# A change to a kernel

A Trainium2 kernel in Tile for eight cores. Each change is traced through the code before it is run; then its result is given, and at the end why.

## The inputs

From the reference program:

~~~python
D_MODEL = 2048
BATCH = 1
SEQ = 256
DEPTH = 1
N_MEM = 256
D_MIX = D_MODEL
D_CONV = 3 * D_MIX // 8
D_POOL = 3 * D_MIX // 8
D_XATT = D_MIX // 4
CONV_HEAD_DIM = 128
CONV_HEADS = D_CONV // CONV_HEAD_DIM
CONV_WIDTH = 3
POOL_WINDOWS = (2, 4, 8, 16)
POOL_GROUPS = len(POOL_WINDOWS)
POOL_GROUP_DIM = D_POOL // POOL_GROUPS
XATT_HEADS = 4
XATT_HEAD_DIM = D_XATT // XATT_HEADS
D_FF = ((8 * D_MODEL // 3 + 255) // 256) * 256
FFN_CONV_WIDTH = 3
D_IN = 3 * D_CONV + D_POOL + D_XATT
EPS = 1e-6
kernel_name = "hybrid_conv_pool_memxattn_block"
_drawn_inputs = setup_float32
def setup_float32(seed: int = 0) -> dict:
    key = jax.random.key(0)
    ks = jax.random.split(key, 18)
    f32 = jnp.float32
    nrm = lambda k, shape, scale: (jax.random.normal(k, shape, f32) * scale)
    gain = lambda k, shape: 1.0 + 0.05 * jax.random.normal(k, shape, f32)
    L = DEPTH
    return {
        "x": jax.random.normal(ks[0], (BATCH, SEQ, D_MODEL), f32),
        "mem": jax.random.normal(ks[1], (BATCH, N_MEM, D_MODEL), f32),
        "g_mix": gain(ks[2], (L, D_MODEL)),
        "g_mem": gain(ks[3], (L, D_MODEL)),
        "w_in": nrm(ks[4], (L, D_MODEL, D_IN), D_MODEL ** -0.5),
        "conv_w": nrm(ks[5], (L, CONV_WIDTH, D_CONV), CONV_WIDTH ** -0.5),
        "pool_w": nrm(ks[6], (L, POOL_GROUPS, POOL_GROUP_DIM, POOL_GROUP_DIM), POOL_GROUP_DIM ** -0.5),
        "pool_scale": gain(ks[7], (L, D_POOL)),
        "w_kv": nrm(ks[8], (L, D_MODEL, 2 * D_XATT), D_MODEL ** -0.5),
        "w_out": nrm(ks[9], (L, D_MIX, D_MODEL), D_MIX ** -0.5),
        "g_ffn": gain(ks[10], (L, D_MODEL)),
        "w_up": nrm(ks[11], (L, D_MODEL, 2 * D_FF), D_MODEL ** -0.5),
        "ffn_conv_w": nrm(ks[12], (L, FFN_CONV_WIDTH, 2 * D_FF), FFN_CONV_WIDTH ** -0.5),
        "ffn_conv_b": nrm(ks[13], (L, 2 * D_FF), 0.01),
        "w_down": nrm(ks[14], (L, D_FF, D_MODEL), D_FF ** -0.5),
        "g_final": gain(ks[15], (D_MODEL,)),
    }
def setup_float32(seed=0):
    import zlib
    import numpy as np
    out = dict(_drawn_inputs(seed))
    spreads = {}
    factors = {'g_mem': 8.0, 'ffn_conv_b': 22.53, 'pool_scale': 7.343, 'g_ffn': 4.476}
    for name, (base, spread) in spreads.items():
        noise = np.random.default_rng([zlib.crc32(name.encode()), seed]).standard_normal(out[name].shape)
        drawn = base * np.exp(spread * noise) if base else spread * noise
        out[name] = __import__('jax').numpy.asarray(drawn.astype(out[name].dtype))
    for name, factor in factors.items():
        out[name] = (out[name] * factor).astype(out[name].dtype)
    return out
def setup_inputs():
    return {k: jnp.asarray(v).astype(jnp.bfloat16) for k, v in setup_float32(0).items()}
~~~

## The kernel

This version passes the check below.

~~~python
import math
import numpy as np
import concourse.bass as bass
from concourse import mybir
from concourse.libnrt import PhysicalAddress, logical_to_physical_core_id, get_dma_mask_from_physical
from concourse.kernels.custom_comms.operand import DstId, remote_transfer
BF = mybir.dt.bfloat16
F32 = mybir.dt.float32
ACTF = mybir.ActivationFunctionType
ALU = mybir.AluOpType
AX = mybir.AxisListType
EPS = 1e-6
S, D, NF = 256, 2048, 704
SCALE = 1.0 / math.sqrt(128.0)
WINDOWS = (2, 4, 8, 16)
def input_shard_spec():
    q = ("core_b", "hbm")
    c8 = ("core_b", "hbm", "core_a")
    r8 = ("core_a", "core_b", "hbm")
    return {
        "x": (None, None, q),
        "mem": (None, None, q),
        "w_in": (None, q, None),
        "w_kv": (None, q, None),
        "w_out": (None, None, c8),
        "w_down": (None, None, c8),
        "g_ffn": (None, c8),
        "g_final": (c8,),
        "g_mix": (None, q),
        "g_mem": (None, q),
        "conv_w": (None, None, r8),
        "pool_scale": (None, r8),
        "pool_w": (None, ("core_a", "core_b"), None, "hbm"),
    }
def _pool_consts():
    p = np.zeros((4, 256, 256), np.float32)
    for g, k in enumerate(WINDOWS):
        for t in range(256):
            lo = max(0, t - k + 1)
            p[g, lo:t + 1, t] = 1.0 / (t + 1 - lo)
            p[g, t, t] -= 1.0
    return np.concatenate([p[:, :128, :], p[:, 128:, 128:]], axis=2)
def _np_bf16(a):
    import ml_dtypes
    return a.astype(ml_dtypes.bfloat16)
def kernel(tc, ins, outs):
    nc = tc.nc
    out = outs[0]
    ident_d = nc.inline_tensor(_np_bf16(np.eye(128, dtype=np.float32)))
    pool_d = nc.inline_tensor(_np_bf16(_pool_consts()))
    SEMS = 18
    pid = nc.sync.partition_id()
    qa = pid // 4
    with tc.sbuf_pool(name="sb", bufs=1) as sb, tc.psum_pool(name="ps", bufs=8) as pp:
        def t(shape, dt=BF, name=None):
            return sb.tile(shape, dt, name=name)
        def ps(shape, dt=F32):
            return pp.tile(shape, dt, tag="ps", name="ps")
        sa_cm = tc.sbuf_pool(name="sa", bufs=1)
        sa = sa_cm.__enter__()
        def ta(shape, dt=BF, name=None):
            return sa.tile(shape, dt, name=name)
        rKV = t([128, 4, 516], name="rKV")
        rQ = t([128, 4, 134], name="rQ")
        rCV = t([128, 4, 576], name="rCV")
        rPV = t([128, 4, 384], name="rPV")
        eATT = t([128, 8, 128], name="eATT")
        eCV = t([96, 8, 256], name="eCV")
        ePL = t([96, 8, 256], name="ePL")
        eX = [t([128, 8, 256], name=f"eX{c}") for c in range(2)]
        eSQ = t([8, 256], F32, name="eSQ")
        eA = [t([128 if i < 5 else 64, 8, 256], name=f"eA{i}") for i in range(6)]
        eO = [t([128, 8, 258], name=f"eO{i}") for i in range(2)]
        sKV = t([128, 2, 516], name="sKV")
        sQ = t([128, 4, 134], name="sQ")
        sCV = t([128, 4, 576], name="sCV")
        sPV = t([128, 2, 384], name="sPV")
        shared = [rKV, rQ, rCV, rPV, eATT, eCV, ePL, *eX, eSQ, *eA, *eO]
        SP = nc.sync
        gates = {}
        def gate(name, *dmas):
            gates.setdefault(name, []).extend(dmas)
        def release(name, inst):
            for d in gates.pop(name):
                tc.add_manual_dep(d.ins, inst.ins.name, mybir.DependencyInfo(
                    mybir.DependencyClass.Sync, mybir.DependencyReason.DATA), reason="gate")
        ident = t([128, 128], name="ident")
        nc.scalar.dma_start(out=ident[:], in_=ident_d[:, :])
        memt = ta([128, 2, 512], name="memt")
        SP.dma_start(out=memt[:], in_=ins["mem"][0].rearrange("(t p) d -> p t d", p=128))
        xt = ta([128, 2, 512], name="xt")
        nc.scalar.dma_start(out=xt[:], in_=ins["x"][0].rearrange("(t p) d -> p t d", p=128))
        wkv = ta([128, 4, 512], name="wkv")
        kvd = ins["w_kv"][0].rearrange("(k p) f -> p k f", p=128)
        SP.dma_start(out=wkv[:, :, 0:256], in_=kvd[:, :, bass.ds(qa * 256, 256)])
        SP.dma_start(out=wkv[:, :, 256:512], in_=kvd[:, :, bass.ds(qa * 256 + 512, 256)])
        wind = ins["w_in"][0].rearrange("(k p) f -> p k f", p=128)
        wq = ta([128, 4, 256], name="wq")
        SP.dma_start(out=wq[:], in_=wind[:, :, bass.ds(qa * 256 + 3072, 256)])
        wcv = ta([128, 3, 4, 384], name="wcv")
        for i, off in enumerate((768, 1536, 0)):
            SP.dma_start(out=wcv[:, i], in_=wind[:, :, bass.ds(qa * 384 + off, 384)])
        wpv = ta([128, 4, 384], name="wpv")
        SP.dma_start(out=wpv[:], in_=wind[:, :, bass.ds(qa * 384 + 2304, 384)])
        vA = t([14, 128], name="vA")
        nc.vector.memset(vA[:], 0.0)
        r4 = lambda ap: ap[0].rearrange("(k p) -> k p", p=128)
        PQ = nc.gpsimd
        PQ.dma_start(out=vA[0:4, :], in_=r4(ins["g_mem"]))
        PQ.dma_start(out=vA[4:8, :], in_=r4(ins["g_mix"]))
        PQ.dma_start(out=vA[8:10, :], in_=r4(ins["g_ffn"]))
        PQ.dma_start(out=vA[10:13, 0:96], in_=ins["conv_w"][0])
        PQ.dma_start(out=vA[13:14, 0:96], in_=ins["pool_scale"][:, :])
        pcst = t([128, 384], name="pcst")
        pcd = pool_d[:, :, :].rearrange("g p f -> p g f")
        SP.dma_start(out=pcst[:].unsqueeze(1), in_=pcd[:, bass.ds(pid // 2, 1), :])
        pw = t([96, 2, 96], name="pw")
        SP.dma_start(out=pw[:], in_=ins["pool_w"][0, 0].rearrange("(k p) f -> p k f", p=96))
        xown = t([128, 2, 256], name="xown")
        SP.dma_start(out=xown[:], in_=ins["x"][0].rearrange("(t p) d -> p t d", p=128)[:, :, bass.ds(qa * 256, 256)])
        wo96 = t([96, 16, 256], name="wo96")
        wo128 = t([128, 4, 256], name="wo128")
        for lo in (0, 8):
            gate("wo", SP.dma_start(out=wo96[:, lo:lo + 8], in_=ins["w_out"][0, 96 * lo:96 * lo + 768].rearrange("(k p) f -> p k f", p=96)))
        gate("wo", SP.dma_start(out=wo128[:], in_=ins["w_out"][0, 1536:2048].rearrange("(k p) f -> p k f", p=128)))
        wup = [t([128, 8, 1408], name=f"wup{c}") for c in range(2)]
        upd = ins["w_up"][0].rearrange("(j a c p) f -> c p a j f", j=4, a=2, c=2, p=128)
        n = 0
        for lo, hi in ((0, 384), (384, 704)):
            for gv in range(2):
                for c in range(2):
                    for a in range(2):
                        d = SP.dma_start(out=wup[c][:, 4 * a:4 * a + 4, gv * 704 + lo:gv * 704 + hi],
                                         in_=upd[c, :, a, :, bass.ds(pid * 704 + gv * 5632 + lo, hi - lo)])
                        gate(f"up{n}", d)
                        n += 1
        vBall = t([48, 128], name="vBall")
        nc.vector.memset(vBall[:], 0.0)
        fcw = ins["ffn_conv_w"][0]
        fcb = ins["ffn_conv_b"][:, :]
        for gv in range(2):
            off = pid * 704 + gv * 5632
            for src, row, w in ((fcw, gv * 18, 3), (fcb, 36 + gv * 6, 1)):
                for k in range(w):
                    SP.dma_start(out=vBall[row + 6 * k:row + 6 * k + 5, :], in_=src[k, bass.ds(off, 640)].rearrange("(k p) -> k p", p=128))
                    SP.dma_start(out=vBall[row + 6 * k + 5:row + 6 * k + 6, 64 * gv:64 * gv + 64], in_=src[k:k + 1, bass.ds(off + 640, 64)])
        gfin = t([128, 256], name="gfin")
        SP.dma_start(out=gfin[:], in_=ins["g_final"][:].unsqueeze(0).broadcast_to([128, 256]))
        wdm = t([128, 8, 5, 256], name="wdm")
        wdt = t([64, 8, 256], name="wdt")
        wdd = ins["w_down"][0].rearrange("(r k) f -> k r f", r=8)
        for i in range(5):
            gate("down", SP.dma_start(out=wdm[:, :, i, :], in_=wdd[128 * i:128 * i + 128]))
        gate("down", SP.dma_start(out=wdt[:], in_=wdd[640:704]))
        wz = t([128, 512], name="wz")
        nc.vector.memset(wz[:], 0.0)
        pwarm = ps([128, 512])
        def warm(k):
            for _ in range(k):
                nc.tensor.matmul(pwarm[:], wz[:, 0:128], wz[:], start=True, stop=True)
        warm(8)
        nc.scalar.preload_act_table_set("natural_log_exp_and_others")
        epsc = t([128, 1], F32, name="epsc")
        nc.vector.memset(epsc[:], EPS)
        ones_b = t([128, 1], name="ones_b")
        nc.vector.memset(ones_b[:], 1.0)
        ones8 = t([8, 128], F32, name="ones8")
        nc.vector.memset(ones8[:], 1.0)
        with tc.collective(replica_groups=[list(range(8))], shared_outs=[b[:] for b in shared], sems=SEMS) as cc:
            sem = iter(cc.sems)
            def quad(dst, src_of):
                s = next(sem)
                for arm in tc.SwitchCoreId([mybir.EngineType.Pool], n=256):
                    lg, node = arm.logical % 128, arm.node_id_4
                    me_r = lg % 8
                    a, j = me_r // 4, me_r % 4
                    me = logical_to_physical_core_id(lg, node, trn_type="TRN2")
                    tr = []
                    for dj in range(4):
                        other = logical_to_physical_core_id(lg - me_r + 4 * a + dj, node, trn_type="TRN2")
                        full = get_dma_mask_from_physical(me, other)
                        mask = 0xF << (4 * dj)
                        assert full & mask == mask, (lg, node, dj, hex(full))
                        pa = PhysicalAddress.from_phys(other)
                        tr.append(remote_transfer(dst_ids=[DstId(rid=pa.rid, pnc=pa.pnc)], dma_engine_mask=mask,
                                                  remote_sem=s.sem, src=src_of(dj), dst=dst[:, j, :]))
                    cc.remote_dma_fused(tr)
                cc.wait_inc(s, 16, acquire=[dst[:]])
            def allg(dst, src, pat="R p f -> S p R f"):
                s = next(sem)
                inc = cc.remote_dma_broadcast_einops(dst, src, remote_sem=s, repeat=pat)
                cc.wait_inc(s, inc, acquire=[dst])
            pv_ = ps([128, 14], BF)
            nc.tensor.transpose(pv_[:], vA[:], ident[0:14, 0:14])
            vecA = t([128, 14], F32, name="vecA")
            nc.vector.tensor_copy(vecA[:], pv_[:])
            sq_junk = t([128, 512], name="sqj")
            def prep(src, gcol, name):
                ss = t([128, 2], F32, name=name + "ss")
                pT = ps([128, 4, 256], BF)
                for tt in range(2):
                    for k in range(4):
                        nc.tensor.transpose(pT[:, k, tt * 128:tt * 128 + 128], src[:, tt, k * 128:k * 128 + 128], ident[:])
                xT = ta([128, 4, 256], name=name + "T")
                for k in range(4):
                    g = vecA[:, gcol + k:gcol + k + 1]
                    if k % 2:
                        nc.scalar.activation(xT[:, k, :], pT[:, k, :], ACTF.Copy, scale=g)
                    else:
                        nc.vector.tensor_scalar_mul(xT[:, k, :], pT[:, k, :], g)
                for tt in range(2):
                    nc.scalar.activation(sq_junk[:], src[:, tt, :], ACTF.Square, accum_out=ss[:, tt:tt + 1])
                return xT, ss
            def hilo(dst, n, src):
                nc.vector.tensor_copy(dst[:, 0:n], src)
                nc.vector.tensor_tensor(dst[:, n:2 * n], src, dst[:, 0:n], ALU.subtract)
            def proj(xT, w, n, tt):
                p = ps([128, n])
                for k in range(4):
                    nc.tensor.matmul(p[:], xT[:, k, tt * 128:tt * 128 + 128], w[:, k, :], start=k == 0, stop=k == 3)
                return p
            memT, ssm = prep(memt, 0, "mem")
            for tt in range(2):
                p = proj(memT, wkv, 512, tt)
                for h in range(2):
                    o = sKV[:, h, 0:512].rearrange("p (kv t c) -> p kv t c", kv=2, t=2)[:, :, tt, :]
                    i = p[:].rearrange("p (kv h c) -> p kv h c", kv=2, h=2)[:, :, h, :]
                    if h:
                        nc.scalar.copy(o, i)
                    else:
                        nc.vector.tensor_copy(o, i)
            for h in range(2):
                hilo(sKV[:, h, 512:516], 2, ssm[:])
            quad(rKV, lambda dj: sKV[:, dj // 2, :])
            xT, ssx = prep(xt, 4, "x")
            for tt in range(2):
                p = proj(xT, wq, 256, tt)
                for h in range(2):
                    dj = 2 * h + tt
                    if h:
                        nc.scalar.copy(sQ[:, dj, 0:128], p[:, 128 * h:128 * h + 128])
                    else:
                        nc.vector.tensor_copy(sQ[:, dj, 0:128], p[:, 128 * h:128 * h + 128])
                    hilo(sQ[:, dj, 128:132], 2, ssx[:])
                    hilo(sQ[:, dj, 132:134], 1, ssx[:, tt:tt + 1])
            quad(rQ, lambda dj: sQ[:, dj, :])
            for i in range(3):
                for tt in range(2):
                    p = proj(xT, wcv[:, i], 384, tt)
                    o = sCV[:, :, tt * 288 + i * 96:tt * 288 + i * 96 + 96]
                    iv = p[:].rearrange("p (j c) -> p j c", j=4)
                    if tt:
                        nc.scalar.copy(o, iv)
                    else:
                        nc.vector.tensor_copy(o, iv)
            quad(rCV, lambda dj: sCV[:, dj, :])
            for tt in range(2):
                p = proj(xT, wpv, 384, tt)
                o = sPV[:, :, tt * 192:tt * 192 + 192]
                iv = p[:].rearrange("p (h c) -> p h c", h=2)
                if tt:
                    e = nc.scalar.copy(o, iv)
                else:
                    nc.vector.tensor_copy(o, iv)
            release("wo", e)
            release("up0", e)
            quad(rPV, lambda dj: sPV[:, dj // 2, :])
            def rstd_of(aps, name):
                n = sum(ap.shape[2] // 2 for ap in aps)
                r = t([128, n], F32, name=name)
                o = 0
                for ap in aps:
                    m = ap.shape[2] // 2
                    nc.vector.tensor_reduce(r[:, o:o + m], ap.rearrange("p s (h n) -> p n s h", h=2), AX.XY, ALU.add)
                    o += m
                nc.scalar.activation(r[:], r[:], ACTF.Ln, bias=epsc[:], scale=1.0 / D)
                nc.scalar.activation(r[:], r[:], ACTF.Exp, scale=-0.5)
                return r
            rm = rstd_of([rKV[:, :, 512:516]], "rm")
            dm = t([128, 2, 128], name="dm")
            for tt in range(2):
                nc.vector.tensor_scalar_mul(dm[:, tt, :], ident[:], rm[:, tt:tt + 1])
            pk = ps([128, 256])
            for tt in range(2):
                for s in range(4):
                    nc.tensor.matmul(pk[:, tt * 128:tt * 128 + 128], rKV[:, s, tt * 128:tt * 128 + 128], dm[:, tt, :], start=s == 0, stop=s == 3)
            kT = t([128, 256], name="kT")
            nc.scalar.copy(kT[:], pk[:])
            rx = rstd_of([rQ[:, :, 128:132], rQ[:, :, 132:134]], "rx")
            pq = ps([128, 128])
            for s in range(4):
                nc.tensor.matmul(pq[:], rQ[:, s, 0:128], ident[:], start=s == 0, stop=s == 3)
            qT = t([128, 128], name="qT")
            nc.vector.tensor_copy(qT[:], pq[:])
            psc = ps([128, 256])
            nc.tensor.matmul(psc[:], qT[:], kT[:], start=True, stop=True)
            st = t([128, 4], F32, name="st")
            nc.vector.tensor_scalar_mul(st[:, 0:1], rx[:, 2:3], SCALE)
            nc.vector.reduce_max(st[:, 1:2], psc[:], AX.X)
            nc.vector.tensor_scalar(st[:, 1:2], st[:, 1:2], st[:, 0:1], -1.0, ALU.mult, ALU.mult)
            pe = t([128, 256], name="pe")
            nc.scalar.activation(pe[:], psc[:], ACTF.Exp, bias=st[:, 1:2], scale=st[:, 0:1], accum_out=st[:, 2:3])
            nc.vector.reciprocal(st[:, 3:4], st[:, 2:3])
            pn = t([128, 256], name="pn")
            nc.vector.tensor_scalar_mul(pn[:], pe[:], st[:, 3:4])
            pt = ps([128, 2, 128], BF)
            pT = t([128, 2, 128], name="pT")
            for tt in range(2):
                nc.tensor.transpose(pt[:, tt, :], pn[:, tt * 128:tt * 128 + 128], ident[:])
                nc.vector.tensor_scalar_mul(pT[:, tt, :], pt[:, tt, :], rm[:, tt:tt + 1])
            po = ps([128, 128])
            for tt in range(2):
                for s in range(4):
                    nc.tensor.matmul(po[:], rKV[:, s, 256 + tt * 128:256 + tt * 128 + 128], pT[:, tt, :], start=tt + s == 0, stop=tt + s == 4)
            att = t([128, 128], name="att")
            nc.scalar.copy(att[:], po[:])
            allg(eATT[:], att[:])
            dx = t([128, 2, 128], name="dx")
            for tt in range(2):
                nc.vector.tensor_scalar_mul(dx[:, tt, :], ident[:], rx[:, tt:tt + 1])
            pc = []
            for i in range(3):
                p = ps([96, 256])
                for tt in range(2):
                    for s in range(4):
                        nc.tensor.matmul(p[:, tt * 128:tt * 128 + 128], rCV[:, s, tt * 288 + i * 96:tt * 288 + i * 96 + 96], dx[:, tt, :], start=s == 0, stop=s == 3)
                pc.append(p)
            cx = t([96, 256], F32, name="cx")
            nc.scalar.copy(cx[:], pc[1][:])
            u = t([96, 256], F32, name="u")
            nc.vector.tensor_mul(u[:], cx[:], pc[0][:])
            cv = t([96, 256], F32, name="cv")
            nc.scalar.activation(cv[:], u[:], ACTF.Copy, scale=vecA[0:96, 12:13])
            for w in (1, 2):
                nc.vector.scalar_tensor_tensor(cv[:, w:], u[:, :256 - w], vecA[0:96, 12 - w:13 - w], cv[:, w:], ALU.mult, ALU.add)
            cvo = t([96, 256], name="cvo")
            nc.vector.tensor_mul(cvo[:], cv[:], pc[2][:])
            allg(eCV[:], cvo[:])
            pcs = t([128, 384], name="pcs")
            nc.vector.tensor_scalar_mul(pcs[:, 0:256], pcst[:, 0:256], rx[:, 0:1])
            nc.vector.tensor_scalar_mul(pcs[:, 256:384], pcst[:, 256:384], rx[:, 1:2])
            ppo = ps([96, 2, 256])
            for c in range(2):
                for s in range(4):
                    nc.tensor.matmul(ppo[:, c, :], rPV[:, s, c * 96:c * 96 + 96], pcs[:, 0:256], start=s == 0, stop=False)
                for s in range(4):
                    nc.tensor.matmul(ppo[:, c, 128:256], rPV[:, s, 192 + c * 96:192 + c * 96 + 96], pcs[:, 256:384], start=False, stop=s == 3)
            pld = t([96, 2, 256], name="pld")
            nc.vector.tensor_copy(pld[:, 0, :], ppo[:, 0, :])
            nc.scalar.copy(pld[:, 1, :], ppo[:, 1, :])
            pp2 = ps([96, 256])
            for c in range(2):
                nc.tensor.matmul(pp2[:], pw[:, c, :], pld[:, c, :], start=c == 0, stop=c == 1)
            plo = t([96, 256], name="plo")
            e = nc.vector.tensor_scalar_mul(plo[:], pp2[:], vecA[0:96, 13:14])
            for i in (1, 2, 3):
                release(f"up{i}", e)
            allg(ePL[:], plo[:])
            x1r = t([128, 2, 256], name="x1r")
            x1g = t([128, 2, 256], name="x1g")
            x1q = t([128, 2, 256], name="x1q")
            pss = ps([1, 256])
            for c in range(2):
                cs = slice(c * 128, c * 128 + 128)
                p = ps([128, 256])
                for h in range(4):
                    nc.tensor.matmul(p[:], wo128[:, h, cs], eATT[:, 2 * h:2 * h + 2, :].rearrange("p a t -> p (a t)"), start=h == 0, stop=False)
                for tt in range(2):
                    nc.tensor.matmul(p[:, tt * 128:tt * 128 + 128], xown[:, tt, cs], ident[:], start=False, stop=False)
                for r in range(8):
                    nc.tensor.matmul(p[:], wo96[:, r, cs], eCV[:, r, :], start=False, stop=False)
                for r in range(8):
                    nc.tensor.matmul(p[:], wo96[:, 8 + r, cs], ePL[:, r, :], start=False, stop=r == 7)
                e = nc.vector.tensor_scalar_mul(x1g[:, c, :], p[:], vecA[:, 8 + c:9 + c])
                nc.scalar.activation(x1q[:, c, :], p[:], ACTF.Square)
                allg(eX[c][:], x1g[:, c, :])
                nc.tensor.matmul(pss[:], ones_b[:], x1q[:, c, :], start=c == 0, stop=c == 1)
                nc.scalar.copy(x1r[:, c, :], p[:])
            for i in range(4, 16):
                release(f"up{i}", e)
            release("down", e)
            ssr = t([1, 256], F32, name="ssr")
            nc.vector.tensor_copy(ssr[:], pss[:])
            allg(eSQ[:], ssr[:], "R p f -> S (R p) f")
            prs = ps([128, 256])
            nc.tensor.matmul(prs[:], ones8[:], eSQ[:], start=True, stop=True)
            rsb = t([128, 256], F32, name="rsb")
            nc.scalar.activation(rsb[:], prs[:], ACTF.Ln, bias=epsc[:], scale=1.0 / D)
            e = nc.scalar.activation(rsb[:], rsb[:], ACTF.Exp, scale=-0.5)
            with tc.issue_after(e.ins):
                nc.scalar.preload_act_table_set("silu_and_others")
            sa_cm.__exit__(None, None, None)
            sl_cm = tc.sbuf_pool(name="sl", bufs=1, reuse_waits="tile")
            sl = sl_cm.__enter__()
            pB = ps([128, 48], BF)
            nc.tensor.transpose(pB[:], vBall[:], ident[0:48, 0:48])
            vecB = t([128, 48], F32, name="vecB")
            nc.vector.tensor_copy(vecB[:], pB[:])
            vm = t([128, 4], F32, name="vm")
            nc.vector.tensor_add(vm[:, 0:3], vecB[:, 5:18:6], vecB[:, 23:36:6])
            nc.vector.tensor_add(vm[:, 3:4], vecB[:, 41:42], vecB[:, 47:48])
            def vb(gv, w, i):
                if i == 5:
                    return vm[:, w:w + 1]
                c = gv * 18 + w * 6 + i if w < 3 else 36 + gv * 6 + i
                return vecB[:, c:c + 1]
            wmx = [t([128, 8, 128], name=f"wmx{c}") for c in range(2)]
            for c in range(2):
                for gv in range(2):
                    nc.vector.tensor_copy(wmx[c][:, :, gv * 64:gv * 64 + 64], wup[c][:, :, gv * 704 + 640:gv * 704 + 704])
            def up_tile(gv, i):
                p = ps([128, 256])
                for c in range(2):
                    for r in range(8):
                        if i < 5:
                            l = wup[c][:, r, gv * 704 + i * 128:gv * 704 + i * 128 + 128]
                        else:
                            l = wmx[c][:, r, :]
                        nc.tensor.matmul(p[:], l, eX[c][:, r, :], start=c + r == 0, stop=c + r == 8)
                uu = sl.tile([128, 256], F32, name="uu", bufs=3)
                nc.vector.tensor_mul(uu[:], p[:], rsb[:])
                v = sl.tile([128, 256], F32, name="uv", bufs=6)
                nc.scalar.activation(v[:], uu[:], ACTF.Identity, bias=vb(gv, 3, i), scale=vb(gv, 2, i))
                for w in (1, 2):
                    nc.vector.scalar_tensor_tensor(v[:, w:], uu[:, :256 - w], vb(gv, 2 - w, i), v[:, w:], ALU.mult, ALU.add)
                return v
            def finish(i, g, v):
                n = 128 if i < 5 else 64
                sg = sl.tile([128, 256], F32, name="sg", bufs=2)
                e = nc.scalar.activation(sg[0:n, :], g[0:n, :], ACTF.Silu)
                if i == 5:
                    v = sl.tile([64, 256], F32, name="vmix")
                    nc.vector.tensor_copy(v[:], g[64:128, :])
                a = t([n, 256], name=f"a{i}")
                nc.vector.tensor_mul(a[:], sg[0:n, :], v[:])
                allg(eA[i][:], a[:])
                return e
            for tiles in ((0, 1, 2), (5, 3, 4)):
                g = {i: up_tile(0, i) for i in tiles}
                for i in tiles:
                    e = finish(i, g[i], up_tile(1, i) if i < 5 else None)
            with tc.issue_after(e.ins):
                nc.scalar.preload_act_table_set("natural_log_exp_and_others")
            for tt in range(2):
                ts = slice(tt * 128, tt * 128 + 128)
                p = ps([128, 256])
                for c in range(2):
                    nc.tensor.matmul(p[:, c * 128:c * 128 + 128], x1r[:, c, ts], ident[:], start=c == 0, stop=False)
                for i in (0, 1, 2, 5, 3, 4):
                    for r in range(8):
                        w = wdm[:, r, i, :] if i < 5 else wdt[:, r, :]
                        nc.tensor.matmul(p[:], eA[i][:, r, ts], w, start=False, stop=i == 4 and r == 7)
                pay = t([128, 258], name=f"pay{tt}")
                sso = t([128, 1], F32, name=f"sso{tt}")
                nc.scalar.activation(sq_junk[:, 0:256], p[:], ACTF.Square, accum_out=sso[:])
                hilo(pay[:, 256:258], 1, sso[:])
                nc.vector.tensor_mul(pay[:, 0:256], p[:], gfin[:])
                allg(eO[tt][:], pay[:])
                rf = t([128, 1], F32, name=f"rf{tt}")
                nc.vector.tensor_reduce(rf[:], eO[tt][:, :, 256:258], AX.XY, ALU.add)
                nc.scalar.activation(rf[:], rf[:], ACTF.Ln, bias=epsc[:], scale=1.0 / D)
                nc.scalar.activation(rf[:], rf[:], ACTF.Exp, scale=-0.5)
                o = sl.tile([128, 2048], BF, name=f"o{tt}")
                ov = o[:].rearrange("p (j a c) -> p a j c", j=4, a=2)
                for a in range(2):
                    nc.vector.tensor_scalar_mul(ov[:, a], eO[tt][:, 4 * a:4 * a + 4, 0:256], rf[:])
                nc.sync.dma_start(out=out[0, ts, :], in_=o[:])
            sl_cm.__exit__(None, None, None)
~~~

## The check

Each version is built for the chip and then run in the instruction-level simulator with its race detector on. The run must end, and the outputs must be finite and agree with the reference within bounds. A version can fail by a data race, a semaphore race, a deadlock, NaN or inf, wrong values, a read of memory that it has not written, or a refusal by the build. The simulator fills memory that was never written with NaN and refuses most reads of bytes that still belong to an earlier tile. Tile gives a tile its slot at its first write; tiles of one tag take their slots in the order in which the code first writes them, while other ready work may be reordered; a deadlock over slots is found when the kernel is built.

## Change 1, to the kernel above

~~~diff
--- before.py
+++ after.py
@@ -51,7 +51,7 @@
     SEMS = 18
     pid = nc.sync.partition_id()
     qa = pid // 4
-    with tc.sbuf_pool(name="sb", bufs=1) as sb, tc.psum_pool(name="ps", bufs=8) as pp:
+    with tc.sbuf_pool(name="sb", bufs=1) as sb, tc.psum_pool(name="ps", bufs=7) as pp:
         def t(shape, dt=BF, name=None):
             return sb.tile(shape, dt, name=name)
         def ps(shape, dt=F32):
@@ -88,12 +88,19 @@
         nc.scalar.dma_start(out=ident[:], in_=ident_d[:, :])
         memt = ta([128, 2, 512], name="memt")
         SP.dma_start(out=memt[:], in_=ins["mem"][0].rearrange("(t p) d -> p t d", p=128))
-        xt = ta([128, 2, 512], name="xt")
-        nc.scalar.dma_start(out=xt[:], in_=ins["x"][0].rearrange("(t p) d -> p t d", p=128))
+        vG = t([8, 128], name="vG")
+        vA = t([6, 128], name="vA")
+        vB = t([44, 128], name="vB")
+        nc.vector.memset(vA[:], 0.0)
+        r4 = lambda ap: ap[0].rearrange("(k p) -> k p", p=128)
+        nc.scalar.dma_start(out=vG[0:4, :], in_=r4(ins["g_mem"]))
+        nc.scalar.dma_start(out=vG[4:8, :], in_=r4(ins["g_mix"]))
         wkv = ta([128, 4, 512], name="wkv")
         kvd = ins["w_kv"][0].rearrange("(k p) f -> p k f", p=128)
         SP.dma_start(out=wkv[:, :, 0:256], in_=kvd[:, :, bass.ds(qa * 256, 256)])
         SP.dma_start(out=wkv[:, :, 256:512], in_=kvd[:, :, bass.ds(qa * 256 + 512, 256)])
+        xt = ta([128, 2, 512], name="xt")
+        SP.dma_start(out=xt[:], in_=ins["x"][0].rearrange("(t p) d -> p t d", p=128))
         wind = ins["w_in"][0].rearrange("(k p) f -> p k f", p=128)
         wq = ta([128, 4, 256], name="wq")
         SP.dma_start(out=wq[:], in_=wind[:, :, bass.ds(qa * 256 + 3072, 256)])
@@ -102,15 +109,10 @@
             SP.dma_start(out=wcv[:, i], in_=wind[:, :, bass.ds(qa * 384 + off, 384)])
         wpv = ta([128, 4, 384], name="wpv")
         SP.dma_start(out=wpv[:], in_=wind[:, :, bass.ds(qa * 384 + 2304, 384)])
-        vA = t([14, 128], name="vA")
-        nc.vector.memset(vA[:], 0.0)
-        r4 = lambda ap: ap[0].rearrange("(k p) -> k p", p=128)
         PQ = nc.gpsimd
-        PQ.dma_start(out=vA[0:4, :], in_=r4(ins["g_mem"]))
-        PQ.dma_start(out=vA[4:8, :], in_=r4(ins["g_mix"]))
-        PQ.dma_start(out=vA[8:10, :], in_=r4(ins["g_ffn"]))
-        PQ.dma_start(out=vA[10:13, 0:96], in_=ins["conv_w"][0])
-        PQ.dma_start(out=vA[13:14, 0:96], in_=ins["pool_scale"][:, :])
+        PQ.dma_start(out=vA[0:2, :], in_=r4(ins["g_ffn"]))
+        PQ.dma_start(out=vA[2:5, 0:96], in_=ins["conv_w"][0])
+        PQ.dma_start(out=vA[5:6, 0:96], in_=ins["pool_scale"][:, :])
         pcst = t([128, 384], name="pcst")
         pcd = pool_d[:, :, :].rearrange("g p f -> p g f")
         SP.dma_start(out=pcst[:].unsqueeze(1), in_=pcd[:, bass.ds(pid // 2, 1), :])
@@ -118,43 +120,42 @@
         SP.dma_start(out=pw[:], in_=ins["pool_w"][0, 0].rearrange("(k p) f -> p k f", p=96))
         xown = t([128, 2, 256], name="xown")
         SP.dma_start(out=xown[:], in_=ins["x"][0].rearrange("(t p) d -> p t d", p=128)[:, :, bass.ds(qa * 256, 256)])
-        wo96 = t([96, 16, 256], name="wo96")
-        wo128 = t([128, 4, 256], name="wo128")
-        for lo in (0, 8):
-            gate("wo", SP.dma_start(out=wo96[:, lo:lo + 8], in_=ins["w_out"][0, 96 * lo:96 * lo + 768].rearrange("(k p) f -> p k f", p=96)))
-        gate("wo", SP.dma_start(out=wo128[:], in_=ins["w_out"][0, 1536:2048].rearrange("(k p) f -> p k f", p=128)))
-        wup = [t([128, 8, 1408], name=f"wup{c}") for c in range(2)]
-        upd = ins["w_up"][0].rearrange("(j a c p) f -> c p a j f", j=4, a=2, c=2, p=128)
-        n = 0
-        for lo, hi in ((0, 384), (384, 704)):
-            for gv in range(2):
-                for c in range(2):
-                    for a in range(2):
-                        d = SP.dma_start(out=wup[c][:, 4 * a:4 * a + 4, gv * 704 + lo:gv * 704 + hi],
-                                         in_=upd[c, :, a, :, bass.ds(pid * 704 + gv * 5632 + lo, hi - lo)])
-                        gate(f"up{n}", d)
-                        n += 1
-        vBall = t([48, 128], name="vBall")
-        nc.vector.memset(vBall[:], 0.0)
         fcw = ins["ffn_conv_w"][0]
         fcb = ins["ffn_conv_b"][:, :]
         for gv in range(2):
             off = pid * 704 + gv * 5632
-            for src, row, w in ((fcw, gv * 18, 3), (fcb, 36 + gv * 6, 1)):
-                for k in range(w):
-                    SP.dma_start(out=vBall[row + 6 * k:row + 6 * k + 5, :], in_=src[k, bass.ds(off, 640)].rearrange("(k p) -> k p", p=128))
-                    SP.dma_start(out=vBall[row + 6 * k + 5:row + 6 * k + 6, 64 * gv:64 * gv + 64], in_=src[k:k + 1, bass.ds(off + 640, 64)])
+            for src, row, n, tail in ((fcw, gv * 20, 3, 40), (fcb, gv * 20 + 15, 1, 43)):
+                SP.dma_start(out=vB[row:row + 5 * n, :].rearrange("(k i) p -> k i p", k=n), in_=src[:, bass.ds(off, 640)].rearrange("k (i p) -> k i p", p=128))
+                SP.dma_start(out=vB[tail:tail + n, 64 * gv:64 * gv + 64], in_=src[:, bass.ds(off + 640, 64)])
         gfin = t([128, 256], name="gfin")
         SP.dma_start(out=gfin[:], in_=ins["g_final"][:].unsqueeze(0).broadcast_to([128, 256]))
+        wo96 = t([96, 16, 256], name="wo96")
+        wo128 = t([128, 4, 256], name="wo128")
+        wup = [t([128, 8, 1408], name=f"wup{c}") for c in range(2)]
+        upd = ins["w_up"][0].rearrange("(j a c p) f -> c p a j f", j=4, a=2, c=2, p=128)
+        ups = [(lo, hi, gv, c, a) for lo, hi in ((0, 384), (384, 704)) for gv in range(2) for c in range(2) for a in range(2)]
+        def load_up(n):
+            lo, hi, gv, c, a = ups[n]
+            d = SP.dma_start(out=wup[c][:, 4 * a:4 * a + 4, gv * 704 + lo:gv * 704 + hi],
+                             in_=upd[c, :, a, :, bass.ds(pid * 704 + gv * 5632 + lo, hi - lo)])
+            gate(f"up{n}", d)
+        load_up(0)
+        gate("wo", SP.dma_start(out=wo128[:], in_=ins["w_out"][0, 1536:2048].rearrange("(k p) f -> p k f", p=128)))
+        for lo in (0, 8):
+            gate("wo", SP.dma_start(out=wo96[:, lo:lo + 8], in_=ins["w_out"][0, 96 * lo:96 * lo + 768].rearrange("(k p) f -> p k f", p=96)))
+        for n in range(1, 16):
+            load_up(n)
         wdm = t([128, 8, 5, 256], name="wdm")
         wdt = t([64, 8, 256], name="wdt")
         wdd = ins["w_down"][0].rearrange("(r k) f -> k r f", r=8)
-        for i in range(5):
-            gate("down", SP.dma_start(out=wdm[:, :, i, :], in_=wdd[128 * i:128 * i + 128]))
-        gate("down", SP.dma_start(out=wdt[:], in_=wdd[640:704]))
+        for i in (0, 1, 2, 5, 3, 4):
+            if i < 5:
+                gate("down", SP.dma_start(out=wdm[:, :, i, :], in_=wdd[128 * i:128 * i + 128]))
+            else:
+                gate("down", SP.dma_start(out=wdt[:], in_=wdd[640:704]))
         wz = t([128, 512], name="wz")
         nc.vector.memset(wz[:], 0.0)
-        pwarm = ps([128, 512])
+        pwarm = pp.tile([128, 512], F32, tag="warm", name="warm", bufs=1)
         def warm(k):
             for _ in range(k):
                 nc.tensor.matmul(pwarm[:], wz[:, 0:128], wz[:], start=True, stop=True)
@@ -166,7 +167,9 @@
         nc.vector.memset(ones_b[:], 1.0)
         ones8 = t([8, 128], F32, name="ones8")
         nc.vector.memset(ones8[:], 1.0)
-        with tc.collective(replica_groups=[list(range(8))], shared_outs=[b[:] for b in shared], sems=SEMS) as cc:
+        ET = mybir.EngineType
+        with tc.manual_schedule(engines={ET.PE, ET.DVE, ET.Activation, ET.Pool, ET.SP}), \
+                tc.collective(replica_groups=[list(range(8))], shared_outs=[b[:] for b in shared], sems=SEMS) as cc:
             sem = iter(cc.sems)
             def quad(dst, src_of):
                 s = next(sem)
@@ -190,27 +193,27 @@
                 s = next(sem)
                 inc = cc.remote_dma_broadcast_einops(dst, src, remote_sem=s, repeat=pat)
                 cc.wait_inc(s, inc, acquire=[dst])
-            pv_ = ps([128, 14], BF)
-            nc.tensor.transpose(pv_[:], vA[:], ident[0:14, 0:14])
-            vecA = t([128, 14], F32, name="vecA")
-            nc.vector.tensor_copy(vecA[:], pv_[:])
             sq_junk = t([128, 512], name="sqj")
-            def prep(src, gcol, name):
-                ss = t([128, 2], F32, name=name + "ss")
+            def prep_t(src):
                 pT = ps([128, 4, 256], BF)
                 for tt in range(2):
                     for k in range(4):
                         nc.tensor.transpose(pT[:, k, tt * 128:tt * 128 + 128], src[:, tt, k * 128:k * 128 + 128], ident[:])
+                return pT
+            def prep_e(pT, gcol, name):
                 xT = ta([128, 4, 256], name=name + "T")
                 for k in range(4):
-                    g = vecA[:, gcol + k:gcol + k + 1]
+                    g = vecG[:, gcol + k:gcol + k + 1]
                     if k % 2:
                         nc.scalar.activation(xT[:, k, :], pT[:, k, :], ACTF.Copy, scale=g)
                     else:
                         nc.vector.tensor_scalar_mul(xT[:, k, :], pT[:, k, :], g)
+                return xT
+            def prep_s(src, name):
+                ss = t([128, 2], F32, name=name + "ss")
                 for tt in range(2):
                     nc.scalar.activation(sq_junk[:], src[:, tt, :], ACTF.Square, accum_out=ss[:, tt:tt + 1])
-                return xT, ss
+                return ss
             def hilo(dst, n, src):
                 nc.vector.tensor_copy(dst[:, 0:n], src)
                 nc.vector.tensor_tensor(dst[:, n:2 * n], src, dst[:, 0:n], ALU.subtract)
@@ -219,30 +222,43 @@
                 for k in range(4):
                     nc.tensor.matmul(p[:], xT[:, k, tt * 128:tt * 128 + 128], w[:, k, :], start=k == 0, stop=k == 3)
                 return p
-            memT, ssm = prep(memt, 0, "mem")
-            for tt in range(2):
-                p = proj(memT, wkv, 512, tt)
+            pmT = prep_t(memt)
+            pvg = ps([128, 8], BF)
+            nc.tensor.transpose(pvg[:], vG[:], ident[0:8, 0:8])
+            vecG = t([128, 8], F32, name="vecG")
+            nc.vector.tensor_copy(vecG[:], pvg[:])
+            memT = prep_e(pmT, 0, "mem")
+            ssm = prep_s(memt, "mem")
+            ev = []
+            pk2 = [proj(memT, wkv, 512, tt) for tt in range(2)]
+            pxT = prep_t(xt)
+            for tt in range(2):
                 for h in range(2):
                     o = sKV[:, h, 0:512].rearrange("p (kv t c) -> p kv t c", kv=2, t=2)[:, :, tt, :]
-                    i = p[:].rearrange("p (kv h c) -> p kv h c", kv=2, h=2)[:, :, h, :]
+                    i = pk2[tt][:].rearrange("p (kv h c) -> p kv h c", kv=2, h=2)[:, :, h, :]
                     if h:
                         nc.scalar.copy(o, i)
                     else:
                         nc.vector.tensor_copy(o, i)
-            for h in range(2):
-                hilo(sKV[:, h, 512:516], 2, ssm[:])
+                if tt == 0:
+                    xT = prep_e(pxT, 4, "x")
+                    for h in range(2):
+                        hilo(sKV[:, h, 512:516], 2, ssm[:])
             quad(rKV, lambda dj: sKV[:, dj // 2, :])
-            xT, ssx = prep(xt, 4, "x")
+            ssx = prep_s(xt, "x")
+            pA = ps([128, 6], BF)
+            nc.tensor.transpose(pA[:], vA[:], ident[0:6, 0:6])
+            vecA = t([128, 6], F32, name="vecA")
+            nc.vector.tensor_copy(vecA[:], pA[:])
             for tt in range(2):
                 p = proj(xT, wq, 256, tt)
-                for h in range(2):
-                    dj = 2 * h + tt
-                    if h:
-                        nc.scalar.copy(sQ[:, dj, 0:128], p[:, 128 * h:128 * h + 128])
-                    else:
-                        nc.vector.tensor_copy(sQ[:, dj, 0:128], p[:, 128 * h:128 * h + 128])
-                    hilo(sQ[:, dj, 128:132], 2, ssx[:])
-                    hilo(sQ[:, dj, 132:134], 1, ssx[:, tt:tt + 1])
+                o = sQ[:].rearrange("p (h t) c -> p h t c", h=2)[:, :, tt, 0:128]
+                iv = p[:].rearrange("p (h c) -> p h c", h=2)
+                nc.vector.tensor_copy(o, iv)
+            for dj in range(4):
+                hilo(sQ[:, dj, 128:132], 2, ssx[:])
+                e = nc.vector.tensor_copy(sQ[:, dj, 132:134], sQ[:, dj, 128 + dj % 2:132:2])
+            release("up0", e)
             quad(rQ, lambda dj: sQ[:, dj, :])
             for i in range(3):
                 for tt in range(2):
@@ -263,20 +279,14 @@
                 else:
                     nc.vector.tensor_copy(o, iv)
             release("wo", e)
-            release("up0", e)
             quad(rPV, lambda dj: sPV[:, dj // 2, :])
-            def rstd_of(aps, name):
-                n = sum(ap.shape[2] // 2 for ap in aps)
+            def rstd_of(ap, n, name):
                 r = t([128, n], F32, name=name)
-                o = 0
-                for ap in aps:
-                    m = ap.shape[2] // 2
-                    nc.vector.tensor_reduce(r[:, o:o + m], ap.rearrange("p s (h n) -> p n s h", h=2), AX.XY, ALU.add)
-                    o += m
+                nc.vector.tensor_reduce(r[:], ap.rearrange("p s (h n) -> p n s h", h=2), AX.XY, ALU.add)
                 nc.scalar.activation(r[:], r[:], ACTF.Ln, bias=epsc[:], scale=1.0 / D)
                 nc.scalar.activation(r[:], r[:], ACTF.Exp, scale=-0.5)
                 return r
-            rm = rstd_of([rKV[:, :, 512:516]], "rm")
+            rm = rstd_of(rKV[:, :, 512:516], 2, "rm")
             dm = t([128, 2, 128], name="dm")
             for tt in range(2):
                 nc.vector.tensor_scalar_mul(dm[:, tt, :], ident[:], rm[:, tt:tt + 1])
@@ -286,7 +296,8 @@
                     nc.tensor.matmul(pk[:, tt * 128:tt * 128 + 128], rKV[:, s, tt * 128:tt * 128 + 128], dm[:, tt, :], start=s == 0, stop=s == 3)
             kT = t([128, 256], name="kT")
             nc.scalar.copy(kT[:], pk[:])
-            rx = rstd_of([rQ[:, :, 128:132], rQ[:, :, 132:134]], "rx")
+            rx = rstd_of(rQ[:, :, 128:132], 2, "rx")
+            rxo = rstd_of(rQ[:, :, 132:134], 1, "rxo")
             pq = ps([128, 128])
             for s in range(4):
                 nc.tensor.matmul(pq[:], rQ[:, s, 0:128], ident[:], start=s == 0, stop=s == 3)
@@ -295,7 +306,7 @@
             psc = ps([128, 256])
             nc.tensor.matmul(psc[:], qT[:], kT[:], start=True, stop=True)
             st = t([128, 4], F32, name="st")
-            nc.vector.tensor_scalar_mul(st[:, 0:1], rx[:, 2:3], SCALE)
+            nc.vector.tensor_scalar_mul(st[:, 0:1], rxo[:], SCALE)
             nc.vector.reduce_max(st[:, 1:2], psc[:], AX.X)
             nc.vector.tensor_scalar(st[:, 1:2], st[:, 1:2], st[:, 0:1], -1.0, ALU.mult, ALU.mult)
             pe = t([128, 256], name="pe")
@@ -330,9 +341,9 @@
             u = t([96, 256], F32, name="u")
             nc.vector.tensor_mul(u[:], cx[:], pc[0][:])
             cv = t([96, 256], F32, name="cv")
-            nc.scalar.activation(cv[:], u[:], ACTF.Copy, scale=vecA[0:96, 12:13])
+            nc.scalar.activation(cv[:], u[:], ACTF.Copy, scale=vecA[0:96, 4:5])
             for w in (1, 2):
-                nc.vector.scalar_tensor_tensor(cv[:, w:], u[:, :256 - w], vecA[0:96, 12 - w:13 - w], cv[:, w:], ALU.mult, ALU.add)
+                nc.vector.scalar_tensor_tensor(cv[:, w:], u[:, :256 - w], vecA[0:96, 4 - w:5 - w], cv[:, w:], ALU.mult, ALU.add)
             cvo = t([96, 256], name="cvo")
             nc.vector.tensor_mul(cvo[:], cv[:], pc[2][:])
             allg(eCV[:], cvo[:])
@@ -352,7 +363,7 @@
             for c in range(2):
                 nc.tensor.matmul(pp2[:], pw[:, c, :], pld[:, c, :], start=c == 0, stop=c == 1)
             plo = t([96, 256], name="plo")
-            e = nc.vector.tensor_scalar_mul(plo[:], pp2[:], vecA[0:96, 13:14])
+            e = nc.vector.tensor_scalar_mul(plo[:], pp2[:], vecA[0:96, 5:6])
             for i in (1, 2, 3):
                 release(f"up{i}", e)
             allg(ePL[:], plo[:])
@@ -371,7 +382,7 @@
                     nc.tensor.matmul(p[:], wo96[:, r, cs], eCV[:, r, :], start=False, stop=False)
                 for r in range(8):
                     nc.tensor.matmul(p[:], wo96[:, 8 + r, cs], ePL[:, r, :], start=False, stop=r == 7)
-                e = nc.vector.tensor_scalar_mul(x1g[:, c, :], p[:], vecA[:, 8 + c:9 + c])
+                e = nc.vector.tensor_scalar_mul(x1g[:, c, :], p[:], vecA[:, c:c + 1])
                 nc.scalar.activation(x1q[:, c, :], p[:], ACTF.Square)
                 allg(eX[c][:], x1g[:, c, :])
                 nc.tensor.matmul(pss[:], ones_b[:], x1q[:, c, :], start=c == 0, stop=c == 1)
@@ -387,36 +398,30 @@
             rsb = t([128, 256], F32, name="rsb")
             nc.scalar.activation(rsb[:], prs[:], ACTF.Ln, bias=epsc[:], scale=1.0 / D)
             e = nc.scalar.activation(rsb[:], rsb[:], ACTF.Exp, scale=-0.5)
-            with tc.issue_after(e.ins):
-                nc.scalar.preload_act_table_set("silu_and_others")
+            nc.scalar.preload_act_table_set("silu_and_others")
             sa_cm.__exit__(None, None, None)
             sl_cm = tc.sbuf_pool(name="sl", bufs=1, reuse_waits="tile")
             sl = sl_cm.__enter__()
-            pB = ps([128, 48], BF)
-            nc.tensor.transpose(pB[:], vBall[:], ident[0:48, 0:48])
-            vecB = t([128, 48], F32, name="vecB")
+            pB = ps([128, 44], BF)
+            nc.tensor.transpose(pB[:], vB[:], ident[0:44, 0:44])
+            vecB = t([128, 44], F32, name="vecB")
             nc.vector.tensor_copy(vecB[:], pB[:])
-            vm = t([128, 4], F32, name="vm")
-            nc.vector.tensor_add(vm[:, 0:3], vecB[:, 5:18:6], vecB[:, 23:36:6])
-            nc.vector.tensor_add(vm[:, 3:4], vecB[:, 41:42], vecB[:, 47:48])
             def vb(gv, w, i):
-                if i == 5:
-                    return vm[:, w:w + 1]
-                c = gv * 18 + w * 6 + i if w < 3 else 36 + gv * 6 + i
+                c = 40 + w if i == 5 else gv * 20 + w * 5 + i
                 return vecB[:, c:c + 1]
             wmx = [t([128, 8, 128], name=f"wmx{c}") for c in range(2)]
             for c in range(2):
                 for gv in range(2):
                     nc.vector.tensor_copy(wmx[c][:, :, gv * 64:gv * 64 + 64], wup[c][:, :, gv * 704 + 640:gv * 704 + 704])
-            def up_tile(gv, i):
-                p = ps([128, 256])
-                for c in range(2):
-                    for r in range(8):
-                        if i < 5:
-                            l = wup[c][:, r, gv * 704 + i * 128:gv * 704 + i * 128 + 128]
-                        else:
-                            l = wmx[c][:, r, :]
-                        nc.tensor.matmul(p[:], l, eX[c][:, r, :], start=c + r == 0, stop=c + r == 8)
+            def up_mm(p, gv, i, c):
+                for r in range(8):
+                    l = wup[c][:, r, gv * 704 + i * 128:gv * 704 + i * 128 + 128] if i < 5 else wmx[c][:, r, :]
+                    nc.tensor.matmul(p[:], l, eX[c][:, r, :], start=c + r == 0, stop=c + r == 8)
+            def up_tile(gv, i, p=None):
+                if p is None:
+                    p = ps([128, 256])
+                    for c in range(2):
+                        up_mm(p, gv, i, c)
                 uu = sl.tile([128, 256], F32, name="uu", bufs=3)
                 nc.vector.tensor_mul(uu[:], p[:], rsb[:])
                 v = sl.tile([128, 256], F32, name="uv", bufs=6)
@@ -436,11 +441,14 @@
                 allg(eA[i][:], a[:])
                 return e
             for tiles in ((0, 1, 2), (5, 3, 4)):
-                g = {i: up_tile(0, i) for i in tiles}
+                pg = {i: ps([128, 256]) for i in tiles}
+                for c in range(2):
+                    for i in tiles:
+                        up_mm(pg[i], 0, i, c)
+                g = {i: up_tile(0, i, pg[i]) for i in tiles}
                 for i in tiles:
                     e = finish(i, g[i], up_tile(1, i) if i < 5 else None)
-            with tc.issue_after(e.ins):
-                nc.scalar.preload_act_table_set("natural_log_exp_and_others")
+            nc.scalar.preload_act_table_set("natural_log_exp_and_others")
             for tt in range(2):
                 ts = slice(tt * 128, tt * 128 + 128)
                 p = ps([128, 256])
~~~

### Trace

1. Hunks in order.
   - `ps` pool goes from `bufs=8` to 7.
   - `vA [14,128]` splits into `vG [8,128]` and `vA [6,128]`; `vBall [48,128]` becomes `vB [44,128]`. `xt` moves to SP.
   - The `vB` loads are merged into 3-D patterns. `up0` is issued ahead of `wo`, and `wdt` moves inside the down loads.
   - `pwarm` gets its own tag "warm" with `bufs=1`.
   - `tc.manual_schedule` covers five engines.
   - `prep` splits into `prep_t`, `prep_e` and `prep_s`. The KV and x work is interleaved.
   - sQ's last two columns become a strided copy. `up0` is released after sQ.
   - `rstd_of` takes one operand; `rxo` is new. The vecA columns are renumbered.
   - `issue_after` is dropped twice. `vm` is dropped and `vb` renumbered.
   - `up_mm` runs c outer over three banks.

2. PSUM banks. Tag "ps" has 7 and "warm" 1, and the Trainium skill's PSUM page gives 8 banks of 2 KiB. `pT [128,4,256]` bf16 is 2048 bytes, `ppo` 2048 and `pk2` 512 fp32 = 2048. Each fits one bank, so the total is exactly 8.

3. Does a slot cycle arise with 7 slots and PE in code order? First writes: pmT 1, pvg 2, pk2 3 and 4, pxT 5, pA 6, first wq product 7, second wq product to pvg's slot 2. Slot 2 frees after the vecG copy, which the KV products already needed. The six cv products then take slots freed by memT, the sKV copies, xT, vecA and the first sQ copy, all earlier in the ACT and DVE code. In the middle, `pc` holds three banks and `ppo` and `pp2` follow; their readers do not wait for later PE work. In the last stage `pg` holds three, then one `up_tile(1, i)` bank at a time. At most four are live there, besides older tiles draining. No cycle.

4. Engine order across PE, ACT and DVE. DVE runs the vecG copy (needs pvg), even memT columns, sKV tt=0, even xT columns (needs pxT), hilo of ssm, then sKV tt=1. PE issues pmT, pvg, KV tt=0, KV tt=1, pxT. KV needs memT, which needs vecG and pmT only. ACT does memT odd columns, the mem squares, sKV h=1 and xT odd columns. hilo of ssm waits on ACT squares placed earlier. `vecA` needs pA, which PE issues before the wq products. Every wait points backwards in the code.

5. Gates on SP. Issue order is up0, wo128, wo96 twice, up1 to up15, down. `up0` waits on the last sQ copy, which needs xt, wq and the gains, all issued earlier. `wo` waits on the sPV copy (wpv earlier). up1 to up3 wait on plo, which needs pw and pcst, also earlier. up4 to up15 and down wait on the second x1g multiply, which needs wo, already ahead of them. The DVE `wmx` copies wait for up8 to up15 after that release. `gates.pop` finds each name once: up0, wo, 1 to 3, 4 to 15, down. No DMA sits behind one that waits for it. How the builder joins these earlier DMAs to the pinned SP order is not printed.

6. Collectives with Pool in code order: quad KV, Q, CV, PV, then the gathers. Every core runs the same order, and the payload of a send needs only receives from earlier collectives. The counts are 4 quads, eATT, eCV, ePL, two eX, eSQ, six eA and two eO: 4+3+2+1+6+2 = 18, equal to `SEMS`. Closed.

7. Gains. `vG` has no memset, but rows 0:4 and 4:8 are written over all 128 columns. vecG columns 0–3 and 4–7 match `gcol` 0 and 4. `vA` keeps its memset; rows 0:2, 2:5 and 5:6 are loaded. The conv taps read column 4, then 3:4 and 2:3, the old 12, 11, 10 shifted by 8. pool_scale is column 5, and g_ffn is `c:c+1`. Right.

8. `vB` has no memset either. gv=0: conv rows 0–14, bias 15–19. gv=1: 20–34 and 35–39. Tails: rows 40–42 and 43, columns 0:64 and 64:128. By logical indices all 44 × 128 elements are written. `vb` reads `gv*20 + w*5 + i`; bias w=3 gives 15+i, and i=5 gives 40+w. First (0,0,0) is column 0, middle (1,2,3) is 33, last (1,3,4) is 39. Tail row 40+w holds the gate in partitions 0–63 and the value in 64–127, the sum `vm` used to form.

9. Is the destination pattern of those loads legal? `vB[row:row + 5 * n, :].rearrange("(k i) p -> k i p", k=n)` has dim 0 stepping five partitions and dim 1 stepping one. The skill's DMA page warns that an SBUF-side DMA whose later dim steps partitions builds and runs but mis-addresses on the chip; it exempts a destination walked through a DGE shape register. If only dim 0 selected partitions, rows such as 1–4 would stay unwritten and `transpose(pB[:], vB[:], …)` would read NaN. The printed lines do not show the lowering of this runtime-offset DMA, nor whether the simulator applies that addressing. For n=1 the leading dim has size 1. The bytes are right by the pattern's indices; this stays the open risk.

10. sQ. hilo puts hi0, hi1, lo0, lo1 in 128–131. The copy reads `128 + dj % 2:132:2`: dj=0 gives 128 and 130, dj=3 gives 129 and 131. These are the hi and lo of tt = dj%2, matching `dj = 2h + tt`. `rxo` reduces columns 132:134 into one column, and `st` reads it. `rx` columns 0 and 1 remain for dx and pcs. All operands sit in SBUF on the same partitions.

11. `up_mm` groups. Each `pg[i]` owns its bank, so a start at c=r=0 clears no other group's bits. Three tiles run c=0, then c=1, and stop falls at c=1, r=7 (sum 8). "uv" holds three g and up to three v, six buffers. `uu` with three frees in DVE and ACT order.

12. Activation tables. Silu's preload now follows the Exp on ACT by code order, and the second preload follows the last Silu. Pinned order replaces the removed `issue_after` edges.

13. Space, in bytes. Receive, gather and send buffers 74448. Weights 79872. Input constants and scratch 5248. Later tiles 22792. Small tiles about 1330. `sa` 26624. The sum is about 210314 against about 212,800, some 2.5 KB spare before padding; growth is about 224 bytes. `sl` needs 20480, under `sa`. It fits.

14. Weighing. Slots, gates, semaphore count, columns and groups all close. The riskiest new access is the partition-stepping write into `vB`; the index map in step 8 covers every row if the DMA is taken as written, and step 9 leaves its lowering undecided. Should it bite, unwritten rows reach the `pB` transpose first. The forecast leans to a pass.

Verdict before the run: it passes the check (chance of passing: 62 in 100).

### Result

The version read memory that it had not written, or went out of bounds.

~~~text
concourse.bass_interp.WorkerFailure: Worker process crashed during simulation: 1 (exit code 1), 2 (exit code 1), 3 (exit code 1), 4 (exit code 1), 5 (exit code 1), 6 (exit code 1), 7 (exit code 1), 8 (exit code 1)
Worker 1 raised ValueError: vB_135: access pattern [[640, 3], [1, 640]] at element offset 0, with 2-byte elements, spans bytes [0, 1280) of each partition, counted from the tensor's first byte there, but the tensor's bytes there are [0, 256). On trn2 a run past the end does not wrap into the next partition: it lands on whatever is allocated after the tensor in the same one. Keep the access inside the tensor, or allocate one tensor that covers the whole range
(The other workers' errors are in this exception's `raised`, and on stderr.)
~~~

## Trying a fix

Step 9 found this fault. The message's `vB` pattern `[[640, 3], [1, 640]]` is the `k=n` view for `n` = 3: its later dims run 1280 bytes inside a 256-byte row. The `n` = 1 view shares the slip; each `k` needs its own five-row write.

~~~diff
--- before.py
+++ after.py
@@ -126,5 +126,6 @@
             off = pid * 704 + gv * 5632
             for src, row, n, tail in ((fcw, gv * 20, 3, 40), (fcb, gv * 20 + 15, 1, 43)):
-                SP.dma_start(out=vB[row:row + 5 * n, :].rearrange("(k i) p -> k i p", k=n), in_=src[:, bass.ds(off, 640)].rearrange("k (i p) -> k i p", p=128))
+                for k in range(n):
+                    SP.dma_start(out=vB[row + 5 * k:row + 5 * k + 5, :], in_=src[k, bass.ds(off, 640)].rearrange("(i p) -> i p", p=128))
                 SP.dma_start(out=vB[tail:tail + n, 64 * gv:64 * gv + 64], in_=src[:, bass.ds(off + 640, 64)])
         gfin = t([128, 256], name="gfin")
~~~

Each write now has dim 0 stepping one partition over five rows and 128 elements inside the row, the form the passing kernel used. Rows 0 to 39 are filled by eight writes and rows 40 to 43 by the four tails, so the `pB` transpose reads only written data. Space and gates are unchanged. The remaining risk is a fault later in the pinned order or the new slots, which the crash may have hidden; a pass is likelier. Chance of passing: 82 in 100.

The patched version passed the check.

The pass confirms that row-by-row `vB` writes cure the refused load; the patched version was not run on a chip. The `fcw` merge is given up, so main loads go from four to eight, while the tail merge stays. No run showed that the `n` = 1 view "shares the slip"; that was a guess at its lowering. "Each `k` needs its own" write is too strong: a layout with taps along the partition would avoid the step too.

## Why change 1 failed

Only dim 0 of an SBUF-side pattern selects partitions; later dims step inside that partition's row. The Trainium skill's DMA page states this rule; the message gives its consequence, that a run past the end of the tensor's row stays in the same partition. The original kernel was protected because each tap's five rows of `vBall` had a DMA of their own. On a chip the data would go wrong too: the page says, as measured on trn2, that such a pattern lands in unrelated SBUF bytes.

The trace in hindsight. Step 9 reached the right line and cited the right rule, then left it undecided: "The printed lines do not show the lowering of this runtime-offset DMA, nor whether the simulator applies that addressing." The runtime offset `off` sits only in `in_`. The destination's `row` and `n` are Python constants, so the page's exemption for a destination walked through a shape register had no hold, and the warning applied as it stood. Multiplying out would have closed it: 5 × 128 × 2 bytes against the 128 × 2 of one row.

Step 8 took the write map from flat indices ("all 44 × 128 elements are written"), which is the reading that the page denies. Step 14 then weighed that map as a defence.

Steps 9 and 14 also placed the first symptom at the `pB` transpose, reading unwritten rows. The refusal comes earlier, at the load.

The space, bank and semaphore counts recheck correctly, and the patched version, which leaves them alone, passed.

To carry over. When several loads are merged into one DMA, write out the [step, count] pairs of its SBUF side and compare the bytes that the dims after the first span with the tensor's bytes per partition. Treat an overrun as a failure; the page exempts only a destination walked through a DGE shape register, which may step partitions in later dims.
